# A change to a kernel

A Trainium2 kernel in Tile. Each change is traced through the code before it is run; then its result is given, and at the end why.

## The inputs

From the reference program:

~~~python
D_MODEL = 1024
BATCH = 1
SEQ = 1024
DEPTH = 1
CHUNK = 64
MIX_WIDTH = D_MODEL
RET_WIDTH = MIX_WIDTH // 2
RWKV_WIDTH = MIX_WIDTH - RET_WIDTH
RET_HEADS = 4
RET_HEAD_DIM = RET_WIDTH // RET_HEADS
RWKV_HEAD_DIM = 64
RWKV_HEADS = RWKV_WIDTH // RWKV_HEAD_DIM
DECAY_LORA = 64
AAA_LORA = 64
GATE_LORA = 128
RWKV_COLS = 3 * RWKV_WIDTH + DECAY_LORA + AAA_LORA + GATE_LORA
IN_COLS = 4 * RET_WIDTH + RWKV_COLS
N_GROUPS = 4
EXPERTS_PER_GROUP = 8
N_EXPERTS = N_GROUPS * EXPERTS_PER_GROUP
TOP_K = 2
D_EXPERT = 512
MOE_BLOCK = 128
ROPE_BASE = 10000.0
NORM_EPS = 1e-6
RET_GN_EPS = 1e-5
RWKV_GN_EPS = 64e-5
MLA_HEADS = 8
MLA_Q_LORA = 256
MLA_KV_LORA = 128
MLA_NOPE_DIM = 64
MLA_ROPE_DIM = 32
MLA_V_DIM = 64
ROPE_THETA = 10000.0
Q_BLOCK = 128
SC_DIM = 256
SC_WIDTH = 3
SSD_HEADS = 4
SSD_HEAD_DIM = 64
SSD_GROUPS = 2
SSD_STATE = 128
SSD_CONV_WIDTH = 4
SSD_CHUNK = 128
FFN_DIM = 2816
FFN_CONV_WIDTH = 3
MLA_QK_DIM = MLA_NOPE_DIM + MLA_ROPE_DIM
D_IN = sum(IN_WIDTHS)
def setup_inputs(seed=0):
    out = dict(first_inputs(seed))
    for name, value in second_inputs(seed + 1).items():
        if name != "x":
            out[name + "_2"] = value
    return out
def setup_inputs(seed=0):
    import zlib
    import numpy as np
    out = dict(_drawn_inputs(seed))
    spreads = {}
    factors = {'rwkv_k_k': 2.984,
     'b_route_group': 3.036,
     'norm_mix_post_2': 3.482,
     'norm_ffn_pre_2': 3.415,
     'norm_ffn_post_2': 17.771,
     'mla_q_norm_2': 8.0,
     'mla_kv_norm_2': 8.0,
     'ssd_conv_b_2': 3.513,
     'ssd_d_2': 49.375,
     'ssd_norm_2': 23.698,
     'ffn_conv_b_2': 3.478}
    for name, (base, spread) in spreads.items():
        noise = np.random.default_rng([zlib.crc32(name.encode()), seed]).standard_normal(out[name].shape)
        drawn = base * np.exp(spread * noise) if base else spread * noise
        out[name] = __import__('jax').numpy.asarray(drawn.astype(out[name].dtype))
    for name, factor in factors.items():
        out[name] = (out[name] * factor).astype(out[name].dtype)
    return out
~~~

## The kernel

This version passes the check below. Parts that the changes do not touch are left out, as marked.

~~~python
import math
from contextlib import ExitStack
import numpy as np
import concourse.bacc as bacc
import concourse.bass as bass
import concourse.tile as tile
from concourse import mybir
from concourse.bass_utils import run_bass_kernel_spmd
from concourse.masks import make_identity
F32 = mybir.dt.float32
F32R = mybir.dt.float32r
BF = mybir.dt.bfloat16
# ... lines 13 to 17 left out
P = 128
D = 1024
S = 1024
# ... lines 21 to 23 left out
def rsqrt(K, out, x):
    K.nc.gpsimd.tensor_tensor(out, x, K.mhalf.to_broadcast(list(x.shape)), op=OP.pow)
# ... lines 26 to 32 left out
    def __call__(self, name, bufs=1, space=None):
# ... lines 34 to 58 left out
        self.slots, self.n = [], 0
# ... lines 60 to 62 left out
    def tile(self, shape, dt, name, bufs):
        p, n = self.slots[self.n % bufs]
        self.n += 1
        return p.tile(shape, dt, name=name, bufs=n)
# ... lines 67 to 70 left out
def host1(i):
# ... lines 72 to 81 left out
    up = np.block([[f["rwkv_w_up"][0], pad], [pad, f["rwkv_a_up"][0]]])
    o["lora_up"] = np.ascontiguousarray(up.reshape(P, 2, 4, P).transpose(2, 0, 1, 3)).reshape(4, P, 256)
# ... lines 84 to 115 left out
    o["final_gain"] = f["final_norm_gain"].reshape(1, D)
# ... lines 117 to 119 left out
FD, FB = 2816, 22
QC = {"pre": 0, "qn": 8, "kvn": 10, "sc": 11, "cw": 17, "cb": 41, "sn": 47, "fpre": 49, "fw": 57, "fb": 189}
NQC = 233
def host2(i):
# ... lines 124 to 136 left out
    hd = [np.concatenate([nope[:, :, h], rp[:, :, h], sw[:, :, h]] if h % 2 == 0 else
                         [rp[:, :, h], sw[:, :, h], nope[:, :, h]], axis=-1) for h in range(8)]
    o["w2_q"] = np.ascontiguousarray(np.stack(hd, axis=2).reshape(2, P, 1024).transpose(1, 0, 2)).reshape(P, 2048)
# ... lines 140 to 150 left out
    o["mix_post"], o["ffn_post"] = f["norm_mix_post"], f["norm_ffn_post"]
    o["w2_out"] = f["w_out"][0]
    o["ffn_up"] = np.ascontiguousarray(f["ffn_w_up"][0].reshape(8, P, 2 * FB, P).transpose(2, 1, 0, 3)).reshape(2 * FB, P, 1024)
    o["ffn_down"] = f["ffn_w_down"][0]
    return o
HD, C = 64, 64
NB, NJ = 2, 2
# ... lines 158 to 162 left out
def row_scale(K, pool, sums, n, eps, name, engine=None):
    m = pool.tile(list(sums.shape), F32, name=name + "_m")
    (engine or K.nc.vector).tensor_scalar(m, sums, 1.0 / n, eps, op0=OP.mult, op1=OP.add)
    r = pool.tile(list(sums.shape), F32, name=name + "_r")
    rsqrt(K, r, m)
    return r
def split_in(nc, pool, raw, bufs, name="w"):
    hi = pool.tile(list(raw.shape), F32R, name=name + "hi", bufs=bufs)
# ... lines 171 to 174 left out
def split_w(nc, pool, raw, bufs, name="w"):
    hi = pool.tile(list(raw.shape), F32R, name=name + "hi", bufs=bufs)
    lo = pool.tile(list(raw.shape), F32R, name=name + "lo", bufs=bufs)
# ... lines 178 to 180 left out
def row_sums(nc, pool, rows, name="ss", junk="junk", bufs=1):
    ss = pool.tile([P, len(rows)], F32, name=name)
    for i, x in enumerate(rows):
        nc.scalar.activation(pool.tile([P, D], F32, name=junk, bufs=bufs), x, AF.Square, accum_out=ss[:, i:i + 1])
    return ss
def normed_T(nc, tc, K, load, gains, xhi, xlo, pool, ps, G=2, between=lambda q: None, scales=None, xbufs=4,
             names=("junk", "xn"), behind=None):
    V = nc.vector
    scales = scales or (lambda rows: row_scale(K, pool, row_sums(nc, pool, rows, junk=names[0], bufs=xbufs if names[0] == names[1] else 1), D, EPS, "nr"))
    for q in range(NT // G):
        with ExitStack() as ctx:
            if q and behind:
                ctx.enter_context(tc.issue_after(behind[-1].ins))
            rows = load(range(G * q, G * q + G))
        r = scales(rows)
        xn = []
        for i in range(G):
            y = pool.tile([P, D], F32, name=names[1], bufs=xbufs)
# ... lines 199 to 204 left out
        s = slice(q * G * P, (q + 1) * G * P)
# ... lines 206 to 216 left out
def scaled_T(nc, K, tiles, xhi, xlo, pool, ps, then=lambda t: None):
    for t, (x, r) in enumerate(tiles):
        s = slice(t * P, (t + 1) * P)
        dg = pool.tile([P, P], F32, name="diag")
        nc.vector.tensor_scalar(dg, K.ident, r, None, op0=OP.mult)
# ... lines 222 to 236 left out
    def tile(self, shape, dt, name):
        self.n += 1
        t = self.bank[:, self.n % 2, 0:math.prod(shape[1:])]
        ax = "abc"[:len(shape) - 1]
        return t.rearrange("p (%s) -> p %s" % (" ".join(ax), " ".join(ax)), **dict(zip(ax, shape[1:])))
def mixers1(tc, K, a, mixd, after):
    nc = tc.nc
    V, A, G = nc.vector, nc.scalar, nc.gpsimd
# ... lines 245 to 268 left out
    with tc.tile_pool(name="m1n", bufs=2) as np_, tc.tile_pool(name="m1p", bufs=2, space=PSUM) as ps:
        def load(t):
            x = np_.tile([P, D], F32, name="x", bufs=8)
            nc.sync.dma_start(x, a["x"][t * P:(t + 1) * P])
            return x
        normed_T(nc, tc, K, lambda ts: [load(t) for t in ts], pc[:, 0:8], xhi, xlo, np_, ps, between=lambda q: ws.ahead(2))
# ... lines 275 to 308 left out
    G.affine_select(eye16, eye16, pattern=[[1, 16], [-1, 16]], compare_op=OP.is_equal, fill=0.0, base=0,
                    channel_multiplier=0)
    rkvd = K.dr.tile([14, P, S], F32, name="rkvd")
    vd = K.dr.tile([4, P, 2 * S], F32, name="vd")
    lasts = cp.tile([P, 14], F32, name="lasts")
    def rows_of(b, hf):
        hi, lo = split_w(nc, ww, ws.get(), 4)
        s = slice(hf * 512, (hf + 1) * 512)
# ... lines 317 to 350 left out
    def retention(h):
# ... lines 352 to 358 left out
        for t in range(NT):
# ... lines 360 to 364 left out
            ts_ = slice(t * P, (t + 1) * P)
            p = pj.tile([P, 512], F32, name="pj")
            for k in range(8):
                hi, lo = w[k // 2]
                cs = slice((k % 2) * 512, (k % 2 + 1) * 512)
# ... lines 370 to 433 left out
    def factors(g, q, lup):
        T5 = lambda name, bufs=1: tp.tile([P, NB, T], F32, name=name, bufs=bufs)
        ts_ = slice(q * T, (q + 1) * T)
# ... lines 437 to 462 left out
        for b in range(NB):
            hp = NB * g + b
            A.activation(L[:, b], p[:, 0, b], AF.Tanh, scale=0.5, bias=dc[:, 14 + hp:15 + hp])
            A.activation(tha[:, b], p[:, 1, b], AF.Tanh, scale=0.5, bias=dc[:, 18 + hp:19 + hp])
# ... lines 467 to 489 left out
        for b in range(NB):
            hp = NB * g + b
            A.activation(kp[:, b], tha[:, b], AF.Identity, scale=dc[:, 26 + hp:27 + hp], bias=dc[:, 22 + hp:23 + hp])
            V.scalar_tensor_tensor(kk[:, b], k[:, b], col("kk", hp), p[:, b], op0=OP.mult, op1=OP.mult)
        G.tensor_tensor(kp, kp, k, op=OP.mult)
# ... lines 495 to 500 left out
        for c in range(NC):
            for h in range(2):
                nc.tensor.matmul(p[hs[h], c:c + 1], c4(r)[hs[h], c], K.ones_col[hs[h]], start=True, stop=True)
        bon = lp.tile([P, NC], F32, name="bon")
        V.tensor_copy(bon, p)
        V.scalar_tensor_tensor(kk, tha, 1.0, kk, op0=OP.add, op1=OP.mult)
        BK = tp.tile([P, NC, 2, C], F32, name="BK")
        for h in range(2):
            V.scalar_tensor_tensor(BK[hs[h], :, h, :], c4(kk)[hs[h]], 0.5, c4(L)[hs[h]], op0=OP.mult, op1=OP.mult)
            G.tensor_tensor(BK[hs[h], :, 1 - h, :], c4(kp)[hs[h]], c4(L)[hs[h]], op=OP.mult)
# ... lines 511 to 514 left out
        for c in range(NC):
            for h in range(2):
                nc.tensor.matmul(ps2[h][:, c, :], BK[hs[h], c], AR[hs[h], c], start=True, stop=True)
# ... lines 518 to 521 left out
        for c in range(NC):
            for h in range(2):
                o = hs[1 - h]
                nc.tensor.matmul(p[hs[h], c, :], GR[o, c, h, 0, :], UV[o, c, h, :], start=True, stop=True)
# ... lines 526 to 533 left out
    Q = [slice(32 * q, 32 * q + 32) for q in range(4)]
    hs = [slice(64 * h, 64 * h + 64) for h in range(2)]
# ... lines 536 to 599 left out
    def chain(f, XT, S0):
# ... lines 601 to 612 left out
        for j in range(NJ):
            zs = gv[:, j]
            if not none or j:
# ... lines 616 to 618 left out
                for b in range(NB):
                    for h in range(2):
                        nc.tensor.matmul(z[hs[h], b], f["AR"][hs[h], b * NJ + j, 0, :], St[j][hs[h], b, :],
# ... lines 622 to 624 left out
            for b in range(NB):
                for h in range(2):
                    nc.tensor.matmul(u[hs[h], b], XT[hs[h], b * NJ + j, :], gv[hs[h], j, b], start=True, stop=True)
            V.tensor_copy(UV[hs[0], j, :, 0], u[hs[0]])
            A.activation(UV[hs[1], j, :, 1], u[hs[1]], AF.Copy)
            s = pch.tile([P, NB, C], F32, name="ch")
            for b in range(NB):
                for h in range(2):
                    c = b * NJ + j
                    nc.tensor.matmul(s[hs[h], b], f["BKt"][:, c, 64 * h:64 * h + 64], f["UV"][:, c, h, :],
# ... lines 635 to 642 left out
    def post(g, q, f, lup, St):
        ts_ = slice(q * T, (q + 1) * T)
# ... lines 645 to 647 left out
        for c in range(NC):
            b, j = divmod(c, NJ)
            for h in range(2):
                nc.tensor.matmul(yp[hs[h], c, :], f["AR"][hs[h], c, 1, :], St[j][hs[h], b, :], start=(c == 0), stop=False,
                                 skip_group_check=True)
        for c in range(NC):
            for h in range(2):
                nc.tensor.matmul(yp[hs[h], c, :], f["GR"][:, c, h, 1, :], f["UV"][:, c, h, :], start=False, stop=(c == NC - 1),
                                 skip_group_check=True)
        m = lp.tile([P, NC], F32, name="ym")
        V.tensor_reduce(m, yp, axis=AX.X, op=OP.add)
# ... lines 659 to 664 left out
        V.tensor_reduce(vr, sq, axis=AX.X, op=OP.add)
# ... lines 666 to 671 left out
        G.tensor_tensor(y, y, sq, op=OP.add)
        gp = pi.tile([P, NB, 2, C], F32, name="pi")
        for b in range(NB):
            for h in range(2):
                for j in range(NJ):
                    nc.tensor.matmul(gp[hs[j], b, h], lup[:, b, 256 + 64 * h:320 + 64 * h], sg[:, j * C:(j + 1) * C],
                                     start=True, stop=True)
        gt = tp.tile([P, NB, 2, C], F32, name="ysq")
        A.activation(gt, gp, AF.Copy)
# ... lines 681 to 686 left out
        for j in range(NJ):
            t0 = q * T + j * C
            nc.sync.dma_start(mixd[b:b + NB, :, t0:t0 + C].rearrange("b (h d) t -> d b h t", h=2), gt[hs[j]])
    NQ, NG = S // T, 4 // NB
# ... lines 691 to 704 left out
    def stage1(s):
        g, q = divmod(s, NQ)
        if q == 0:
            lup = lp.tile([P, NB, 384], F32, name="lup", bufs=2)
            for b in range(NB):
                hp = NB * g + b
                nc.sync.dma_start(lup[:, b, 0:256], a["lora_up"][hp])
                nc.sync.dma_start(lup[:, b, 256:384], a["g_up"][:, hp * 128:(hp + 1) * 128])
# ... lines 713 to 722 left out
        with tc.high_priority(offset=PRI):
# ... lines 724 to 744 left out
class Out1:
    def __init__(self, tc, K, a, mixd):
        self.tc, self.K, self.a, self.mixd = tc, K, a, mixd
        self.s_h, self.s_w = Scope(tc, "right"), Scope(tc, "right")
        self.n = 0
    def begin(self):
        nc, a = self.tc.nc, self.a
        self.h = [self.s_h("h%d" % t).tile([P, D], F32, name="h") for t in range(NT)]
        wp = self.s_w("o1w")
        self.whi = wp.tile([P, 8, D], F32R, name="whi")
        self.wlo = wp.tile([P, 8, D], F32R, name="wlo")
# ... lines 756 to 762 left out
    def product(self, t, pp, name):
# ... lines 764 to 767 left out
        load = nc.sync.dma_start(m, self.mixd[:, :, t * P:(t + 1) * P].rearrange("c p t -> p c t"))
        if t >= NT - 3:
            with self.tc.issue_after(load.ins):
# ... lines 771 to 774 left out
        for c in range(2):
            cs = slice(c * 512, (c + 1) * 512)
# ... lines 777 to 786 left out
    def rest(self, xnd, xd, lg, wst):
        tc, nc, K, a = self.tc, self.tc.nc, self.K, self.a
        V, A, G = nc.vector, nc.scalar, nc.gpsimd
        self.wst = wst
        with ExitStack() as ctx:
# ... lines 792 to 800 left out
            g2 = cp.tile([P, D], F32, name="g2")
            nc.sync.dma_start(g2, a["norm2"].to_broadcast([P, D]))
# ... lines 803 to 806 left out
            br = cp.tile([P, 36], F32, name="br")
            nc.sync.dma_start(br, a["b_route"].to_broadcast([P, 36]))
            V.tensor_tensor(wr, wr, g2c[:, :, None].to_broadcast([P, 8, 36]), op=OP.mult)
            def route(t):
# ... lines 811 to 822 left out
                xn = rp.tile([P, D], F32, name="xn")
                A.activation(xn, h, AF.Square, accum_out=ss)
                r = row_scale(K, rp, ss, D, EPS, "n2")
# ... lines 826 to 830 left out
            todo = list(range(NT))
# ... lines 832 to 839 left out
            self.s_h.close()
            return more_weights(tc, wst, self.stored.ins)
NE, NG, EPG, DE = 32, 4, 8, 512
MPRI = 200
SLOTS = 96
# ... lines 845 to 868 left out
def moe(tc, K, a, xn, lg, w12, yd, wst, s_m, then):
# ... lines 870 to 875 left out
    V = nc.vector
# ... lines 877 to 883 left out
        V.tensor_reduce(mx, src, axis=AX.X, op=OP.max)
# ... lines 885 to 888 left out
        V.tensor_reduce(m, e, axis=AX.X, op=OP.max)
# ... lines 890 to 892 left out
    ge, gs, gp = tl([NT, NG], "ge"), tl([NT], "gs"), tl([NT], "gp")
# ... lines 894 to 908 left out
    C = tl([NT, NE], "C", BF)
# ... lines 910 to 945 left out
        V.tensor_scalar(f, pt, 0.0, 8192.0, op0=OP.is_equal, op1=OP.mult)
        V.scalar_tensor_tensor(out_s, pt, -1.0, f, op0=OP.add, op1=OP.add)
        V.tensor_scalar(out_g, out_s, 1, None, op0=OP.logical_shift_right)
# ... lines 949 to 954 left out
    V.tensor_reduce(gs, ge, axis=AX.X, op=OP.add)
    V.reciprocal(gp, gs)
    V.tensor_sub(e2, v2, v1)
    nc.scalar.activation(e2, e2, AF.Exp)
    V.tensor_scalar(wsum, e2, 1.0, None, op0=OP.add)
    V.reciprocal(wsum, wsum)
    V.tensor_mul(w12[:, :, 0], wsum, gp)
    V.tensor_mul(w12[:, :, 1], w12[:, :, 0], e2)
    mx = tl([1], "mxc")
    V.tensor_reduce(mx, cnt, axis=AX.X, op=OP.max)
    over_i = K.keep.tile([P, 1], I32, name="over_i")
    V.tensor_scalar(over_i, mx, float(SLOTS), None, op0=OP.is_gt)
# ... lines 967 to 971 left out
    def expert(xg, idx_g, idx_s, get, nye, last=False):
# ... lines 973 to 1001 left out
        def up():
# ... lines 1003 to 1015 left out
            hd = act.tile([SLOTS, 512], F32, name="hd", bufs=1)
            with tc.high_priority(offset=MPRI):
                nc.scalar.activation(hd, pg, AF.Silu)
                V.tensor_mul(hd, hd, pu)
            st["h"] = hd
        def down():
            p = ps.tile([P, 4, SLOTS], F32, name="mtr")
            for k in range(4):
                nc.tensor.transpose(p[:, k, :], st["h"][:, k::4], K.ident[:SLOTS, :SLOTS])
            hhi, hlo = (act.tile([P, 7, SLOTS], F32R, name="x" + n)[:, 0:4] if last else
                        act.tile([P, 4, SLOTS], F32R, name="h" + n, bufs=1) for n in ("hi", "lo"))
            with tc.high_priority(offset=MPRI):
                nc.scalar.activation(hhi, p, AF.Copy)
                V.tensor_sub(hlo, p, hhi.bitcast(F32))
            py = ps.tile([SLOTS, 1024], F32, name="py", bufs=1)
            for k in range(4):
                hi, lo = split("d", k)
                for c in range(2):
                    mm3(nc, py[:, c * 512:(c + 1) * 512], hhi[:, k, :], hlo[:, k, :],
                        hi[:, c * 512:(c + 1) * 512], lo[:, c * 512:(c + 1) * 512], k == 0, k == 3)
            y = act.tile([SLOTS, D], F32, name="ye", bufs=nye)
            if last:
                V.tensor_copy(y[:, 0:512], py[:, 0:512])
                nc.scalar.activation(y[:, 512:], py[:, 512:], AF.Copy)
            else:
                nc.scalar.activation(y, py, AF.Copy)
            return nc.gpsimd.indirect_dma_start(
                out=yd, out_offset=bass.IndirectOffsetOnAxis(ap=idx_s, axis=0), in_=y, in_offset=None,
                bounds_check=2 * S - 1, oob_is_err=False)
        return gather, xT, up, down
    NX = 2
    xgs = [act.tile([SLOTS, D], F32, name="xg%d" % i, bufs=1) for i in range(NX)]
# ... lines 1048 to 1074 left out
    with tc.If(over > 0):
# ... lines 1076 to 1091 left out
        V.tensor_reduce(nbs, nbf, axis=AX.X, op=OP.add)
        V.tensor_copy(nb, nbs)
        xg = act.tile([SLOTS, D], F32, name="xgo")
# ... lines 1095 to 1122 left out
    V, A = nc.vector, nc.scalar
# ... lines 1124 to 1133 left out
    V.tensor_scalar(n, n, 12582912.0, None, op0=OP.add)
    V.tensor_scalar(n, n, 12582912.0, None, op0=OP.subtract)
# ... lines 1136 to 1157 left out
    V = nc.vector
    e, s, s2, q = (t[:, i] for i in range(4))
    V.scalar_tensor_tensor(e, x, -1.0, x, op0=OP.mult, op1=OP.min)
    nc.scalar.activation(e, e, AF.Exp)
    V.tensor_scalar(s, e, 2.0, None, op0=OP.add)
# ... lines 1163 to 1170 left out
    V.tensor_scalar(e, x, 0.0, None, op0=OP.max)
    V.scalar_tensor_tensor(out, q, 2.0, e, op0=OP.mult, op1=OP.add)
ROWS = 4
def first_loads(tc, a, xd, pc):
# ... lines 1175 to 1186 left out
    fg = p.tile([P, D], F32, name="fg")
    tc.nc.sync.dma_start(fg, a["final_gain"].to_broadcast([P, D]))
    h = [p.tile([P, D], F32, name="h%d" % t) for t in range(ROWS)]
# ... lines 1190 to 1192 left out
def block2(tc, K, a, w12, yd, xd, out, wt, fg, h, s_f):
    nc = tc.nc
    V, A, G = nc.vector, nc.scalar, nc.gpsimd
# ... lines 1196 to 1206 left out
    G.memset(cs[64:128, 1], 1.0)
    yss = qp.tile([P, NT], F32, name="yss")
    xp = s_x("m2x")
    xhi = xp.tile([P, 8, S], F32R, name="xhi")
    xlo = xp.tile([P, 8, S], F32R, name="xlo")
    pj = s_t("m2pj", 4, PSUM)
    up = s_t("m2ut")
    tm0 = up.tile([P, NT, 452], F32, name="tm0")
    ssq = up.tile([P, NT, 2], F32, name="ssq")
    w0 = wt
    ss1 = cp.tile([P, NT], F32, name="ss1")
    with tc.tile_pool(name="m2n", bufs=2) as np_, tc.tile_pool(name="m2np", bufs=2, space=PSUM) as ps:
        def rows(t):
            y = np_.tile([P, 2, D], F32, name="yc", bufs=4)
            src = yd[t * 256:(t + 1) * 256].rearrange("(p k) d -> p k d", k=2)
            for c in ((slice(0, 1), slice(1, 2)) if t == 0 else (slice(0, 2),)):
                nc.sync.dma_start(y[:, c], src[:, c])
            if t < ROWS:
                x = h[t]
            else:
                x = np_.tile([P, D], F32, name="h", bufs=NT - ROWS)
                nc.sync.dma_start(x, xd[t * P:(t + 1) * P])
            for k in range(2):
                V.scalar_tensor_tensor(x, y[:, k], w12[:, t, k:k + 1], x, op0=OP.mult, op1=OP.add)
            junk = lambda: np_.tile([P, D], F32, name="junk", bufs=1)
            A.activation(junk(), x, AF.Square, accum_out=ss1[:, t:t + 1])
            u = y[:, 0]
            (G if t > 1 else V).tensor_tensor(u, x, fg, op=OP.mult)
            ss2 = np_.tile([P, 1], F32, name="ss2")
            A.activation(junk(), u, AF.Square, accum_out=ss2)
            nc.sync.dma_start(xd[t * P:(t + 1) * P], u)
            m = np_.tile([P, 1], F32, name="m12")
            G.tensor_scalar(m, ss1[:, t:t + 1], EPS / D, EPS * EPS, op0=OP.mult, op1=OP.add)
            G.tensor_scalar(ss2, ss2, 1.0 / D, None, op0=OP.mult)
            G.tensor_tensor(m, m, ss2, op=OP.add)
            r = np_.tile([P, 1], F32, name="r12")
            rsqrt(K, r, m)
            return u, r
        def by_token(t):
            ts_ = slice(t * P, (t + 1) * P)
            p = pj.tile([P, 452], F32, name="pj")
            for k in range(8):
                mm3(nc, p, xhi[:, k, ts_], xlo[:, k, ts_], *w0[k], k == 0, k == 7)
            A.activation(tm0[:, t], p, AF.Copy)
            junk = up.tile([P, 384], F32, name="junk")
            A.activation(junk[:, 0:256], tm0[:, t, 0:256], AF.Square, accum_out=ssq[:, t, 0:1])
            A.activation(junk[:, 256:384], tm0[:, t, 256:384], AF.Square, accum_out=ssq[:, t, 1:2])
        scaled_T(nc, K, (rows(t) for t in range(NT)), xhi, xlo, np_, ps, by_token)
    r1 = row_scale(K, cp, ss1, D, EPS, "fn")
    s_f.close()
    s_v = Scope(tc, "right")
    y_cs = s_v("m2v").tile([P, 4, S], F32, name="y_cs")
    y_cv, y_sd = y_cs[:, 0:2], y_cs[:, 2:4]
    ty = s_v("m2y").tile([P, 4 * S], F32, name="tm_y")
    tm = ty[:, 0:NT * 452].rearrange("p (t c) -> p t c", c=452)
    y_at = ty.rearrange("p (k s) -> p k s", k=4)
    s_s = Scope(tc, "right")
    zz = y_sd
    sp = s_s("m2s")
    s_w = Scope(tc, "right")
    wraw = s_w("m2wr")
    ws = Stream(wraw, [([P, 1024], lambda t, b=b: nc.sync.dma_start(t, a["w2_cm"][b])) for b in range(14)], 2, "wc")
    wspl = Ring(wraw, 1)
    ws.ahead(2)
    xbc = [sp.tile([P, S], F32, name="xbc%d" % i) for i in range(6)]
    V.tensor_scalar(ssq[:, :, 0], ssq[:, :, 0], 0.5, None, op0=OP.mult)
    rl = row_scale(K, up, ssq, 128, EPS, "rl")
    V.tensor_copy(tm[:, :, 384:452], tm0[:, :, 384:452])
    for t in range(NT):
        V.tensor_scalar(tm[:, t, 0:256], tm0[:, t, 0:256], rl[:, t, 0:1], None, op0=OP.mult)
        V.tensor_scalar(tm[:, t, 256:384], tm0[:, t, 256:384], rl[:, t, 1:2], None, op0=OP.mult)
    s_t.close()
# ... lines 1279 to 1303 stand in the diff
        hi, lo = wspl.tiles([([P, 1024], "wchi"), ([P, 1024], "wclo")], F32R, 2)
        A.activation(hi, w, AF.Copy)
        V.tensor_sub(lo, w, hi.bitcast(F32))
        for hf in range(2):
            p = pj.tile([P, 512], F32, name="pj")
            for k in range(8):
                mm3(nc, p, hi[:, k * P:(k + 1) * P], lo[:, k * P:(k + 1) * P],
                    xhi[:, k, hf * 512:(hf + 1) * 512], xlo[:, k, hf * 512:(hf + 1) * 512], k == 0, k == 7)
            yield p
    ones = sp.tile([P, P], F32, name="ones")
    V.memset(ones, 1.0)
    tri = sp.tile([P, P], F32, name="tri")
    G.affine_select(tri, ones, pattern=[[1, P]], compare_op=OP.is_ge, fill=0.0, base=0, channel_multiplier=-1)
    aft = sp.tile([P, P], F32, name="aft")
    G.affine_select(aft, ones, pattern=[[-1, P]], compare_op=OP.is_gt, fill=0.0, base=0, channel_multiplier=1)
    dt = sp.tile([P, NT, 4], F32, name="dt")
    adt = sp.tile([P, NT, 4], F32, name="adt")
    ae = sp.tile([P, 4], F32, name="ae")
    dec = sp.tile([P, 3, NT, 4], F32, name="dec")
    def decays(ps):
        V.tensor_tensor(adt, tm[:, :, 448:452], srow[:, 0:1, :].to_broadcast([P, NT, 4]), op=OP.add)
        softplus(nc, xbc[4][:, 0:16 * NT].rearrange("p (i t h) -> p i t h", i=4, t=NT), dt, adt)
        A.activation(ae, srow[:, 1, :], AF.Exp)
        V.scalar_tensor_tensor(adt, dt, -1.0, ae[:, None, :].to_broadcast([P, NT, 4]), op0=OP.mult, op1=OP.mult)
        p = ps.tile([P, 512], F32, name="tr")[:, 0:12 * NT].rearrange("p (i c) -> p i c", i=3)
        for i, m in enumerate((tri, aft, ones)):
            nc.tensor.matmul(p[:, i, :], m, adt.rearrange("p t h -> p (t h)"), start=True, stop=True)
        A.activation(dec.rearrange("p i t h -> p i (t h)"), p, AF.Exp)
    def padded():
        u = up.tile([P, S + 4], F32, name="cu")
        G.memset(u[:, 0:4], 0.0)
        return u
    for j in range(6):
        u = padded()
        for hf, p in enumerate(block()):
            A.activation(u[:, 4 + hf * 512:4 + (hf + 1) * 512], p, AF.Copy)
        b = (j + 2) % 6
        tap = lambda i: half[:, 6 * i + b:6 * i + b + 1]
        y = up.tile([P, S], F32, name="cy")
        A.activation(y, u[:, 4:], AF.Identity, scale=tap(3), bias=half[:, 24 + b:25 + b])
        for i in (2, 1, 0):
            V.scalar_tensor_tensor(y, u[:, 1 + i:1 + i + S], tap(i), y, op0=OP.mult, op1=OP.add)
        th = up.tile([P, S], F32, name="cth", bufs=1)
        A.activation(th, y, AF.Tanh)
        V.scalar_tensor_tensor(xbc[j], th, 1.0, y, op0=OP.add, op1=OP.mult)
        if j == 1:
            with tc.tile_pool(name="m2rt", bufs=1) as rt, tc.tile_pool(name="m2rp", bufs=2, space=PSUM) as ps:
                rope_table(nc, K, a, rt, ps, cs[:, 0], cs[:, 1], xbc[5])
                decays(ps)
    def others():
        for j in range(2):
            for hf, p in enumerate(block()):
                A.activation(zz[:, j, hf * 512:(hf + 1) * 512], p, AF.Copy)
                yield
        for j in range(2):
            tap = lambda i: pc[:, QC["sc"] + 2 * i + j:QC["sc"] + 2 * i + j + 1]
            c = up.tile([P, S], F32, name="cth", bufs=1)
            for hf, p in enumerate(block()):
                A.activation(c[:, hf * 512:(hf + 1) * 512], p, AF.Copy)
                yield
            u = padded()
            for hf, p in enumerate(block()):
                V.tensor_mul(u[:, 4 + hf * 512:4 + (hf + 1) * 512], p, c[:, hf * 512:(hf + 1) * 512])
                yield
            y = up.tile([P, S], F32, name="cy")
            A.activation(y, u[:, 4:], AF.Copy, scale=tap(2))
            for i in (1, 0):
                V.scalar_tensor_tensor(y, u[:, 2 + i:2 + i + S], tap(i), y, op0=OP.mult, op1=OP.add)
            for hf, p in enumerate(block()):
                s = slice(hf * 512, (hf + 1) * 512)
                V.tensor_mul(y_cv[:, j, s], p, y[:, s])
                yield
    s_d = Scope(tc)
# ... lines 1377 to 1383 left out
    def ssd(c):
        s = slice(c * P, (c + 1) * P)
# ... lines 1386 to 1412 left out
        py = pu.tile([P, 2, 256], F32, name="pu")
# ... lines 1414 to 1443 left out
        V.scalar_tensor_tensor(zt, zt, 1.0, zr, op0=OP.add, op1=OP.mult)
# ... lines 1445 to 1462 left out
    s_h, s_l, s_k, s_t = Scope(tc, "right"), Scope(tc, "right"), Scope(tc), Scope(tc)
    kp = s_k("m2k")
    vt = kp.tile([P, NT, 512], F32, name="vt")
    kq = [s_h("m2h").tile([P, 8, S], F32R, name="kq0"), kp.tile([P, 8, S], F32R, name="kq1")]
# ... lines 1467 to 1487 left out
    def latents(i):
        c = (0, 128, 256, 320)[i]
        for q in range(2):
# ... lines 1491 to 1493 left out
            s = slice(q * 512, (q + 1) * 512)
# ... lines 1495 to 1500 left out
    def rope_keys(hf):
        s = slice(hf * 512, (hf + 1) * 512)
        p = pu.tile([P, 512], F32, name="pu")
        nc.tensor.matmul(p, sel[64:128], krT[64:128, s], start=True, stop=True)
        for x, r in enumerate((slice(64, 128), slice(0, 64))):
# ... lines 1506 to 1508 left out
    def rope_copy(hf):
        s = slice(hf * 512, (hf + 1) * 512)
        for x, r in enumerate((slice(64, 128), slice(0, 64))):
            G.tensor_copy(kq[1][r, 2 * x:2 * x + 2, s], kq[0][r, 2 * x:2 * x + 2, s])
    def up_k(i, hf, pu):
        s = slice(hf * 512, (hf + 1) * 512)
        p = pu.tile([P, 512], F32, name="pu")
        c = slice(i * 128, (i + 1) * 128)
        mm3(nc, p, wk[0][:, c], wk[1][:, c], lhi[2][:, s], llo[2][:, s], True, True)
        for x, r in enumerate((slice(0, 64), slice(64, 128))):
# ... lines 1519 to 1521 left out
    def up_v(t):
        s = slice(t * P, (t + 1) * P)
# ... lines 1524 to 1526 left out
    def queries(hd, hf, pu):
        c = slice(hd * 128, (hd + 1) * 128)
        s = slice(hf * 512, (hf + 1) * 512)
# ... lines 1530 to 1533 left out
        V.tensor_mul(q, p, cs[:, hd % 2, s])
        hi, lo = (kq[hd // 2 % 2][:, 4 + 2 * (hd % 2) + j, s] for j in range(2))
# ... lines 1536 to 1557 left out
    V.tensor_scalar(ysr, ysr, 0.5, None, op0=OP.mult)
# ... lines 1559 to 1566 left out
    G.affine_select(neg, neg, pattern=[[-1, P]], compare_op=OP.is_ge, fill=-1.0e30, base=0, channel_multiplier=1)
# ... lines 1568 to 1575 left out
    def scores(qb, hd):
        n = (qb + 1) * P
        kh, kl, qh, ql = (kq[hd // 2 % 2][:, 2 * (hd % 2) + j] for j in (0, 1, 4, 5))
        qs = slice(qb * P, n)
# ... lines 1580 to 1591 left out
        live[qb, hd] = pr
    def values(n, qb, i):
        hds = (2 * i, 2 * i + 1)
        prs = [live.pop((qb, hd)) for hd in hds]
        o = pO[:, n % 4]
        for c in range(0, qb + 1, 4):
# ... lines 1598 to 1609 left out
            for j in range(m):
                k = c + j
                for x, hd in enumerate(hds):
                    nc.tensor.matmul(o[64 * x:64 * x + 64], vt[:, k, hd * 64:(hd + 1) * 64], ts[x][:, j], start=(k == 0), stop=(k == qb))
# ... lines 1614 to 1617 left out
    def out_weights(k):
        for c in range(2):
            raw = rw.tile([P, 512], F32, name="wo")
            s = slice(c * 512, (c + 1) * 512)
# ... lines 1622 to 1626 left out
    for hd in range(2):
        scores(0, hd)
    for n, (qb, i) in enumerate(jobs):
# ... lines 1630 to 1641 left out
        if wo is None and i > 1 and not work:
            s_l.close()
            s_w, s_r = Scope(tc, "right"), Scope(tc, "right")
            w4 = s_w("m2wo").tile([P, 8, S], F32R, name="wo")
            rw = s_r("m2wr", 4)
# ... lines 1647 to 1653 left out
    s_r.close()
# ... lines 1655 to 1660 left out
    order = [0, 1, FB, FB + 1] + [b + FB * i for b in range(2, FB) for i in range(2)]
    up = [([P, 1024], lambda t, b=b: nc.sync.dma_start(t, a["ffn_up"][b])) for b in order]
    ws = Stream(wraw, up, 4, "wf")
# ... lines 1664 to 1667 left out
    gpost = rp.tile([P, D], F32, name="gpost", bufs=1)
    nc.sync.dma_start(gpost, a["mix_post"].to_broadcast([P, D]))
    def post(parts, gain, x, pool):
        m = pool.tile([P, D], F32, name="mix", bufs=1)
        ss = pool.tile([P, 2], F32, name="mss")
        for c, p in enumerate(parts):
            s = slice(c * 512, (c + 1) * 512)
# ... lines 1675 to 1677 left out
        r = row_scale(K, pool, ss[:, 0:1], D, EPS, "mr")
        V.scalar_tensor_tensor(x, m, r, x, op0=OP.mult, op1=OP.add)
        return m
    def mixed(t):
        s = slice(t * P, (t + 1) * P)
        x2 = rp.tile([P, D], F32, name="x2")
# ... lines 1684 to 1690 left out
            V.tensor_sub(lo, y[:, :, s], hi.bitcast(F32))
            ys.append((hi, lo))
        parts = []
        for c in range(2):
            cs_ = slice(c * 512, (c + 1) * 512)
            p = po.tile([P, 512], F32, name="po")
            for k in range(8):
                hi, lo = ys[k // 4]
                last[0] = mm3(nc, p, hi[:, k % 4], lo[:, k % 4], wo[k][0][:, cs_], wo[k][1][:, cs_], k == 0, k == 7)
            parts.append(p)
        m = post(parts, gpost, x2, rp)
        G.dma_start(xd[s], x2)
        ss = rp.tile([P, 1], F32, name="xss")
        A.activation(m, x2, AF.Square, accum_out=ss)
        return x2, row_scale(K, rp, ss, D, EPS, "xr")
    raw = {"t1": y_at[:, :, 0:512], "t4": y_cs[:, :, 0:512], "x22": y_at[:, :, 512:], "t3": y_cs[:, :, 512:]}
    pre = pc[:, QC["fpre"]:QC["fpre"] + 8]
    def weights(b):
        def parts(x):
            hi, lo = wp.tiles([([P, 512], "wfhi"), ([P, 512], "wflo")], F32R, len(wp.slots))
            A.activation(hi, x, AF.Copy)
            V.tensor_sub(lo, x, hi.bitcast(F32))
            return hi, lo
        w = ws.take(1)[0]
        a11, a12 = w[:, 0:512], w[:, 512:1024]
        yield parts(a11)
        yield parts(a12)
        w = ws.take(1)[0]
        a21, a22 = w[:, 0:512], w[:, 512:1024]
        s1, s2, s3, s4 = (up.tile([P, 512], F32, name="ws%d" % i) for i in range(1, 5))
        V.tensor_add(s1, a21, a22)
        V.tensor_sub(s2, s1, a11)
        yield parts(s2)
        V.tensor_sub(s3, a11, a21)
        yield parts(s3)
        yield parts(s1)
        V.tensor_sub(s4, a12, s2)
        yield parts(s4)
        yield parts(a22)
    class Pair:
        def __init__(self, b):
            self.b, self.w = b, weights(b)
            self.a = pj.tile([P, 512], F32, name="pa")
        def product(self, p, x, first):
            hi, lo = next(self.w)
            xh, xl = X[x]
            for k in range(4):
                s = slice(k * P, (k + 1) * P)
                for i, (l, r) in enumerate(((hi[:, s], xl), (lo[:, s], xh), (hi[:, s], xh))):
                    nc.tensor.matmul(p, l, r[:, k], start=first and k == 0 and i == 0, stop=k == 3 and i == 2, skip_group_check=True)
        def kept(self, n):
            s = up.tile([P, 512], F32, name=n)
            A.activation(s, self.a, AF.Copy)
            return s
        def one_two(self):
            self.product(self.a, "x11", True)
            self.e = pj.tile([P, 512], F32, name="pe")
            self.product(self.e, "x21", True)
        def one(self):
            self.product(self.a, "x11", True)
            self.s1 = self.kept("s1")
        def two(self):
            self.e = pj.tile([P, 512], F32, name="pe")
            self.product(self.e, "x21", True)
        def sum_one_two(self):
            self.c = [up.tile([P, S], F32, name="c%d" % i) for i in range(2)]
            V.tensor_add(self.c[0][:, 0:512], self.e, self.s1)
        def six(self):
            self.product(self.a, "t2", False)
            self.s2 = self.kept("s2")
        def seven(self):
            self.d = pd.tile([P, 512], F32, name="pd")
# ... lines 1763 to 1769 stand in the diff
            A.activation(self.c[0][:, 512:], self.a, AF.Copy)
            g = self.conv(0)
            A.activation(g, g, AF.Silu)
            self.product(self.d, "t4", False)
            V.tensor_add(self.c[1][:, 0:512], self.d, self.s2)
            y = self.conv(1)
            V.tensor_mul(y, g, y)
            G.dma_start(hd[self.b], y)
        def conv(self, i):
            b, c = self.b + FB * i, self.c[i]
            tap = lambda i: pc[:, QC["fw"] + 44 * i + b:QC["fw"] + 44 * i + b + 1]
            y = up.tile([P, S], F32, name="y%d" % i)
            A.activation(y, c, AF.Identity, scale=tap(2), bias=pc[:, QC["fb"] + b:QC["fb"] + b + 1])
            for n in (1, 2):
                V.scalar_tensor_tensor(y[:, n:], c[:, 0:S - n], tap(2 - n), y[:, n:], op0=OP.mult, op1=OP.add)
            return y
    pairs, last = [], [None]
    def early(b):
        pairs.append(Pair(b))
        pairs[b].one_two()
    def split_x(n, x, s):
        hi, lo = (y[:, :, s] for y in X[n])
        A.activation(hi, x, AF.Copy)
        V.tensor_sub(lo, x, hi.bitcast(F32))
    for t in range(NT):
        x, r = mixed(t)
        if t == NT - 1:
            with tc.issue_after(last[0].ins):
                early(0)
        dg = rp.tile([P, P], F32, name="diag")
        V.tensor_scalar(dg, K.ident, r, None, op0=OP.mult)
        s = slice(t % 4 * P, (t % 4 + 1) * P)
        new = []
        for q in range(2):
            p = pn.tile([P, 4, P], F32, name="tr")
            for j in range(4):
                k = 4 * q + j
                nc.tensor.matmul(p[:, j], x[:, k * P:(k + 1) * P], dg, start=True, stop=True)
            y = raw[("t1", "t4")[q] if t < 4 else "x22"][:, :, s] if t < 4 or q else rp.tile([P, 4, P], F32, name="xq0", bufs=1)
            V.tensor_tensor(y, p, pre[:, 4 * q:4 * q + 4, None].to_broadcast([P, 4, P]), op=OP.mult)
            if t < 4:
                split_x(("x11", "x21")[q], y, s)
            elif not q:
                V.tensor_sub(raw["t1"][:, :, s], y, raw["t1"][:, :, s])
            new.append(y)
        if t >= 4:
            x12, x22 = new
            t1, t3, t4 = (raw[n][:, :, s] for n in ("t1", "t3", "t4"))
            t2 = rp.tile([P, 4, P], F32, name="xq1", bufs=1)
            V.tensor_sub(t2, x22, t1)
            split_x("t2", t2, s)
            V.tensor_sub(t3, x22, x12)
            V.tensor_sub(t4, t4, t2)
    with tc.issue_after(last[0].ins):
        early(1)
    s_p.close()
    s_w.close()
    s_h.close()
    s_t = Scope(tc)
    tp = s_t("ft")
    X.update({n: [tp.tile([P, 4, 512], F32R, name=n + s) for s in ("hi", "lo")] for n in ("t3", "t1", "x22", "t4")})
    up = s_t("fu")
    pd = s_c("fpj1", 2, PSUM)
    px = s_c("fpj2", 2, PSUM)
    hd = [K.dr.tile([P, S], F32, name="hdn%d" % b) for b in range(FB)]
    def split_sum(n):
        for k in range(0, 4, 2):
# ... lines 1837 to 1862 stand in the diff
    bs = Stream(bring, [([P, 512], f) for f in bl], 4, "br")
# ... lines 1864 to 1869 stand in the diff
        hh, hl, wh, wl = wdp.tiles([([P, 512], n) for n in ("hh", "hl", "wdhi", "wdlo")], F32R, KL + 1)
        for y, hi, lo in ((x, hh, hl), (w, wh, wl)):
            A.activation(hi, y, AF.Copy)
            V.tensor_sub(lo, y, hi.bitcast(F32))
        return (hh, hl), (wh, wl)
    for b in range(FB):
        if b > 1:
            pairs[b].two()
        if b:
            pairs[b].sum_one_two()
            pairs[b].six()
            pairs[b].seven()
            pairs[b].five()
        if b == FB - 1:
            part0 = both(hs.take(1)[0], bs.take(1)[0])
        if 1 < b + 1 < FB:
            pairs.append(Pair(b + 1))
# ... lines 1887 to 1892 stand in the diff
    s_r.close()
    s_t.close()
    s_u.close()
    s_x.close()
    wdp.add(s_c("fdw1", KL), KL)
    hring.add(s_c("fhr1"), 6)
    bring.add(s_c("fbr1"), 2)
    dp, rp = s_c("fds"), s_c("fdo")
# ... lines 1901 to 1907 stand in the diff
        return st.take(n)
    def down(bank, first, value, then=None):
        def block(k):
            x = value(k)
            return part0 if k == 0 and value is plain1 else both(x, load(bs)[0])
        def products(k, i, h, w):
            s = slice(i * P, (i + 1) * P)
            for n, (l, r) in enumerate(((h[0], w[1]), (h[1], w[0]), (h[0], w[0]))):
                nc.tensor.matmul(bank[i], l[:, s], r, start=first and k == 0 and n == 0, stop=k == HB - 1 and n == 2, skip_group_check=True)
        n = HB - KL if then else HB
        for k in range(n):
            h, w = block(k)
            for i in range(4):
                products(k, i, h, w)
        last = [block(k) for k in range(n, HB)]
        for i in range(4) if then else ():
            for k, (h, w) in zip(range(n, HB), last):
# ... lines 1925 to 1942 stand in the diff
        V.tensor_sub(x, x, S2[k])
        return x
    def rows(t):
        x = rp.tile([P, D], F32, name="fx", bufs=5)
        nc.sync.dma_start(x, xd[t * P:(t + 1) * P])
        return x, [None, None], rp.tile([P, 2], F32, name="mss", bufs=5)
    def half_row(st, c, p, room=None):
        x, m, ss = st
        m[c] = p if room is None else room
        A.activation(rp.tile([P, 512], F32, name="mjunk", bufs=2), p, AF.Square, accum_out=ss[:, c:c + 1])
        V.tensor_mul(m[c], p, gp[:, c * 512:(c + 1) * 512])
    def finish(t, st):
        x, m, ss = st
        with tc.high_priority(offset=20):
            V.tensor_add(ss[:, 0:1], ss[:, 0:1], ss[:, 1:2])
            r = row_scale(K, rp, ss[:, 0:1], D, EPS, "mr")
        for c in range(2):
# ... lines 1960 to 1974 stand in the diff
    down(bankA, False, lambda k: S1[k])
    for i in range(4):
        A.activation(o22[:, i], bankA[i], AF.Copy)
        V.tensor_add(o22[:, i], o22[:, i], bankB[i])
    down(bankB, False, lambda k: load(hs)[0])
    for i in range(4):
        V.tensor_add(o21[:, i], o21[:, i], bankB[i])
    for i in range(4):
        st = rows(4 + i)
        half_row(st, 0, o21[:, i])
        half_row(st, 1, o22[:, i])
        finish(4 + i, st)
    sts = [rows(i) for i in range(4)]
    for i, st in enumerate(sts):
        half_row(st, 0, o11[:, i])
    def end(i):
        with tc.high_priority(offset=20):
            half_row(sts[i], 1, bankA[i], rp.tile([P, 512], F32, name="mix", bufs=2))
        finish(i, sts[i])
    down(bankA, False, rest, end)
    s_h.close()
    s_c.close()
class Consts:
    pass
def build(nc, a, out):
    with tile.TileContext(nc, schedule_with_timeline_sim=True) as tc, tc.tile_pool(name="cst", bufs=1) as cst, \
            tc.tile_pool(name="dr", bufs=1, space=bass.MemoryType.DRAM) as dr:
        K = Consts()
        K.cst, K.nc = cst, nc
        K.mhalf = cst.tile([P, 1], F32, name="mhalf")
        nc.gpsimd.memset(K.mhalf, -0.5)
        K.log_g = log_g()
        K.ident = cst.tile([P, P], F32, name="ident")
        make_identity(nc, K.ident)
        K.pc2 = cst.tile([P, NQC], F32, name="pc2")
        nc.sync.dma_start(K.pc2, a["pc2"])
        K.ones_col = cst.tile([P, 1], F32, name="ones_col")
        nc.vector.memset(K.ones_col, 1.0)
        K.ones_bf = cst.tile([P, P], BF, name="ones_bf")
        nc.vector.memset(K.ones_bf, 1.0)
        K.before_bf = cst.tile([P, P], BF, name="before_bf")
        nc.gpsimd.affine_select(K.before_bf, K.ones_bf, pattern=[[1, P]], compare_op=OP.is_gt, fill=0.0, base=0,
                                channel_multiplier=-1)
        K.blk256 = cst.tile([P, NT], F32, name="blk256")
        nc.gpsimd.iota(K.blk256, pattern=[[256, NT]], base=0, channel_multiplier=0,
                       allow_small_or_imprecise_dtypes=True)
        xnd = dr.tile([S, D], F32, name="xnd")
        yd = dr.tile([2 * S, D], F32, name="yd")
        xd = dr.tile([S, D], F32, name="xd")
        K.dr = dr
        mixd = dr.tile([8, P, S], F32, name="mixd")
        s_k = Scope(tc)
        w12 = cst.tile([P, NT, 2], F32, name="w12")
        o1 = Out1(tc, K, a, mixd)
        mixers1(tc, K, a, mixd, o1.early)
        K.keep = s_k("keep")
        lg = K.keep.tile([P, NT, 36], F32, name="lgt")
        s_e = Scope(tc)
        wst = expert_weights(nc, a, s_e("mearly"))
        s_m = o1.rest(xnd, xd, lg, wst)
        first = []
        moe(tc, K, a, xnd, lg, w12, yd, wst, s_m, lambda: first.append(first_loads(tc, a, xd, K.pc2)))
        s_e.close()
        s_k.close()
        block2(tc, K, a, w12, yd, xd, out, *first[0])
def kernel(**inputs):
    arrays = host1(inputs)
    arrays.update(host2(inputs))
    nc = bacc.Bacc("TRN2", target_bir_lowering=False, num_devices=1)
    a = {n: nc.dram_tensor(n, v.shape, mybir.dt.from_np(v.dtype), kind="ExternalInput").ap() for n, v in arrays.items()}
    out = nc.dram_tensor("out", (S, D), F32, kind="ExternalOutput").ap()
    build(nc, a, out)
    res = run_bass_kernel_spmd(nc, [arrays], core_ids=[0]).results[0]
    return np.asarray(res["out"]).reshape(1, S, D)
~~~

## The check

Each version is built for the chip and then run in the instruction-level simulator with its race detector on. The run must end, and the outputs must be finite and agree with the reference within bounds. A version can fail by a data race, a semaphore race, a deadlock, NaN or inf, wrong values, a read of memory that it has not written, or a refusal by the build. The simulator fills memory that was never written with NaN and refuses most reads of bytes that still belong to an earlier tile. Tile gives a tile its slot at its first write; tiles of one tag take their slots in the order in which the code first writes them, while other ready work may be reordered; a deadlock over slots is found when the kernel is built. The race detector takes semaphore waits and drains, with what follows from them, as order. Queue order serves between TensorE's matmuls and transposes, except in the row-tile case below; on another engine it does not order a compute instruction's write after an earlier compute instruction's read, whatever the distance. It also counts as data races, when nothing orders them, two engines on one PSUM bank and 32-partition quadrant, reads included; two matmuls from different row tiles of one tiling mode into one bank and quadrant; and two Pool instructions in which different Q7 cores both read or both write the same 16 partitions, the cores being counted from each operand's start partition. A wait on an engine's compute instruction covers its earlier compute instructions. Most reads of SBUF or PSUM bytes last written under another tensor's name are refused, padding included.

## Change 1, to the kernel above

~~~diff
--- before.py
+++ after.py
@@ -1279,25 +1279,7 @@
     wspl.add(s_w("m2ws"), 1)
     up = s_x("m2u", 2)
     pj = s_x("m2pk", 3, PSUM)
-    HB = FB // 2
-    td = [K.dr.tile([P, 4, 512], F32, name="td%d" % k) for k in range(HB)]
-    wd = a["ffn_down"].rearrange("(k p) (c n) -> k p c n", p=P, c=2)
-    def weight_sums(u):
-        k, s = u // 2, slice(u % 2 * 256, (u % 2 + 1) * 256)
-        t = up.tile([P, 4, 256], F32, name="tq", bufs=1)
-        for r in range(2):
-            nc.sync.dma_start(t[:, 2 * r:2 * r + 2], wd[k + HB * r][:, :, s])
-        b11, b12, b21, b22 = (t[:, i] for i in range(4))
-        V.tensor_sub(b11, b12, b11)
-        V.tensor_sub(b12, b22, b12)
-        V.tensor_sub(b22, b22, b11)
-        V.tensor_sub(b21, b21, b22)
-        nc.gpsimd.dma_start(td[k][:, :, s], t)
-    units = list(range(2 * HB))
     def block():
-        for u in units[:2]:
-            weight_sums(u)
-        del units[:2]
         w = ws.get()
         wk = w.rearrange("p (k c) -> p k c", k=8)
         G.tensor_tensor(wk, wk, pc[:, 0:8, None].to_broadcast([P, 8, P]), op=OP.mult)
@@ -1763,7 +1745,7 @@
             self.product(self.d, "t3", True)
         def five(self):
             self.product(self.a, "t1", False)
-            s4 = self.kept("s4")
+            s4 = self.kept("s1")
             V.tensor_add(self.c[1][:, 512:], self.d, s4)
         def three_four(self):
             self.product(self.a, "x22", False)
@@ -1837,26 +1819,40 @@
             hi, lo = (y[:, k:k + 2] for y in X[n])
             A.activation(hi, raw[n][:, k:k + 2], AF.Copy)
             V.tensor_sub(lo, raw[n][:, k:k + 2], hi.bitcast(F32))
-    for p in pairs:
-        p.s1 = p.kept("s1")
-        if not p.b:
-            p.sum_one_two()
+    pairs[0].s1 = pairs[0].kept("s1")
+    pairs[0].sum_one_two()
     pairs[0].six()
     split_sum("t3")
     pairs[0].seven()
     split_sum("t1")
     pairs[0].five()
+    pairs[1].s1 = pairs[1].kept("s1")
     split_sum("x22")
     split_sum("t4")
     s_v.close()
     s_h = Scope(tc, "right")
+    hp = s_h("fh")
+    HB = FB // 2
+    td = [K.dr.tile([P, 4, 512], F32, name="td%d" % k) for k in range(HB)]
+    wd = a["ffn_down"].rearrange("(k p) (c n) -> k p c n", p=P, c=2)
+    def weight_sums(u):
+        k, s = u // 2, slice(u % 2 * 256, (u % 2 + 1) * 256)
+        t = tqp.tile([P, 4, 256], F32, name="tq")
+        for r in range(2):
+            nc.sync.dma_start(t[:, 2 * r:2 * r + 2], wd[k + HB * r][:, :, s])
+        b11, b12, b21, b22 = (t[:, i] for i in range(4))
+        V.tensor_sub(b11, b12, b11)
+        V.tensor_sub(b12, b22, b12)
+        V.tensor_sub(b22, b22, b11)
+        V.tensor_sub(b21, b21, b22)
+        nc.gpsimd.dma_start(td[k][:, :, s], t)
     T1, T3, T4, T2 = range(4)
     H = lambda k, r: lambda t: nc.sync.dma_start(t, hd[k][:, r * 512:(r + 1) * 512])
     W = lambda k, c: lambda t: nc.sync.dma_start(t, wd[k][:, c])
     T = lambda k, i: lambda t: nc.sync.dma_start(t, td[k][:, i])
     ks = range(HB)
-    hl = [H(0, 0)] + [H(k, 0) for k in ks] + [H(k + HB, r) for k in ks for r in range(2)]
-    hl += [H(k + HB, 1) for k in ks] * 2 + [H(k + HB, 0) for k in ks]
+    hl = [H(k, 0) for k in ks] + [H(*x) for k in ks for x in ((k + HB, 0), (k, 0))]
+    hl += [H(k + HB, 1) for k in ks] * 3 + [H(k + HB, 0) for k in ks]
     bl = [W(k, 0) for k in ks] + [W(k + HB, 0) for k in ks] + [T(k, i) for i in (T2, T3, T1, T4) for k in ks] + [W(k + HB, 1) for k in ks]
     hring, bring, wdp = Ring(s_h("fhr"), 2), Ring(s_h("fbr"), 2), Ring(s_h("fdw"), 1)
     hs = Stream(hring, [([P, 512], f) for f in hl], 8, "hr")
@@ -1864,6 +1860,7 @@
     wraw.add(s_h("fwr1"), 1)
     ws.ahead(4)
     s_r = Scope(tc, "right")
+    tqp = s_r("ftq", 2)
     wp.add(s_r("fw1"), FW2)
     KL = 4
     def both(x, w):
@@ -1887,6 +1884,7 @@
             pairs[b + 1].one()
         pairs[b].three_four()
         ws.ahead(5 if b == 0 else 2 * b + 6)
+        weight_sums(b)
         if b == HB + 1:
             hs.ahead(2)
             bs.ahead(2)
@@ -1901,7 +1899,7 @@
     S1, S2, S3 = ([dp.tile([P, 512], F32, name="s%d_%d" % (i, k)) for k in range(HB)] for i in (1, 2, 3))
     o11, o21, o22 = (dp.tile([P, 4, 512], F32, name=n) for n in ("o11", "o21", "o22"))
     gp = dp.tile([P, D], F32, name="fgp")
-    nc.sync.dma_start(gp, a["ffn_post"].to_broadcast([P, D]))
+    nc.gpsimd.dma_start(gp, a["ffn_post"].to_broadcast([P, D]))
     bankA, bankB = ([q.tile([P, 512], F32, name=n) for q, n in z for _ in range(2)] for z in (((px, "px"), (pj, "pe")), ((pj, "pa"), (pd, "pd"))))
     def load(st, n=1):
         st.ahead(st.n + st.depth)
@@ -1925,18 +1923,17 @@
                 products(k, i, h, w)
             then(i)
     def plain1(k):
-        if k < HB - 2:
-            H(k + 2, 1)(S1[k + 2])
-        a11 = load(hs)[0]
+        G.dma_start(S1[k], hd[k][:, 512:])
+        return load(hs)[0] if k else None
+    def plain2(k):
+        a12, a11 = load(hs, 2)
         V.tensor_sub(S3[k], a11, S1[k])
-        return a11
-    def plain2(k):
-        a12, a22 = load(hs, 2)
-        V.tensor_sub(S2[k], a22, S3[k])
         return a12
+    def second(k):
+        V.tensor_sub(S2[k], load(hs)[0], S3[k])
+        return S2[k]
     def diff(k):
-        a22 = load(hs)[0]
-        V.tensor_add(S1[k], S1[k], a22)
+        V.tensor_add(S1[k], S1[k], load(hs)[0])
         return S3[k]
     def rest(k):
         x = load(hs)[0]
@@ -1960,15 +1957,13 @@
             s = slice(c * 512, (c + 1) * 512)
             V.scalar_tensor_tensor(x[:, s], m[c], r, x[:, s], op0=OP.mult, op1=OP.add)
             nc.sync.dma_start(out[t * P:(t + 1) * P, s], x[:, s])
-    for k in range(2):
-        H(k, 1)(S1[k])
     down(bankA, True, plain1)
     for i in range(4):
         A.activation(o11[:, i], bankA[i], AF.Copy)
     down(bankB, True, plain2)
     for i in range(4):
         V.tensor_add(o11[:, i], o11[:, i], bankB[i])
-    down(bankA, False, lambda k: S2[k])
+    down(bankA, False, second)
     for i in range(4):
         A.activation(o21[:, i], bankA[i], AF.Copy)
     down(bankB, True, diff)
~~~

### Trace

1. The hunks, in order.
- H1: removes `HB`, `td`, `wd`, `weight_sums`, the SBUF tag `tq` in `m2u`, and their calls from `block()`.
- H2: `five()` keeps its copy under tag `s1`, no longer `s4`.
- H3: `pairs[1].kept("s1")` moves behind `pairs[0].five()`. Adds pool `fh`. `td`, `wd` and `weight_sums` are redefined here on pool `tqp`.
- H4: new order of the stream list `hl`.
- H5: pool `ftq`, 2 bufs, tile [128, 4, 256] fp32, in `s_r`.
- H6: `weight_sums(b)` on every trip of the FFN loop.
- H7: `gp` is loaded from the GpSimd queue.
- H8: `plain1` and `plain2` rewritten, `second` added, `diff` inlined.
- H9: the early loads of `S1[0]`, `S1[1]` go; the third `down` uses `second`.

2. H1. Does anything between use the removed names? The printed lines use `HB`, `td` and `wd` only after H3 redefines them. The removed block wrote only `tq` and `td`, so no other tile loses a wait.

3. H2 and H3: can tag `s1` block? `up = s_t("fu")` and `__call__(self, name, bufs=1, ...)` give one slot per tag. Writes in code order:
- pair 0 `s1`: read once, by `V.tensor_add(self.c[0][:, 0:512], self.e, self.s1)` in `sum_one_two`, then free.
- pair 0 `s4`, now tag `s1`: read by `V.tensor_add(self.c[1][:, 512:], self.d, s4)` in the same `five()`. That add needs `c1`, whose slot pair 0 takes first, and `d` from `seven()`.
- pair 1 `s1`: written next, read in trip b=1.
The move in H3 matters here: had pair 1 kept `s1` before pair 0's `five()`, `s4` would wait on a read in trip 1. The new order removes that wait.

4. The loop, by trip.
- b=0: only `three_four()` of pair 0; `1 < b + 1` is false.
- b=1: `sum_one_two` reads pair 1's `s1` and needs slot `c0`, which pair 0's `conv(0)` freed in trip 0. `five()` writes and reads `s4`. `pairs[2].one()` then writes `s1`.
- b=10: `sum_one_two` frees `s1`, `five()` uses it, `pairs[11].one()` takes it.
- b=21: no next pair.
Every reader of a tile of the tag stands before the next writer in code. The values hold too: `pairs[1].a` is touched by no matmul between `early(1)` and `six()` in trip 1, so the later copy is still the `x11` product. No cycle forms on this tag.

5. H6: is `td` filled before it is read? b = 0..21 gives u = 0..21, k = 0..10, and both 256-column halves, the same 22 units as before. `HB + 1` = 12, so `bs.ahead(2)` in trip 12 issues the first entries of `bl`, `W(0, 0)` and `W(1, 0)`, straight from `ffn_down`. `bs.take(1)` in trip 21 takes entry 0. The `T` entries start at index 22. `load` runs `st.ahead(st.n + st.depth)` with depth 4, so index 22 is traced during the second `down`, after the loop. All `td` writes come earlier in code, and `td` are pool tiles of `K.dr`, so Tile sets the write-to-read waits. The arithmetic in `weight_sums` is unchanged, in SBUF on VectorE with both inputs from partition 0.

6. H4 with H8: does the stream match its consumers? The new `hl` has 11 + 22 + 33 + 11 = 77 entries.
- Down 1: `part0 = both(hs.take(1)[0], ...)` takes entry 0, `H(0, 0)`. `plain1(0)` returns `None`, and `part0 if k == 0 and value is plain1` never uses it. k = 1..10 take entries 1..10, `H(k, 0)` = a11. Total 11.
- Down 2: pairs `(k + HB, 0), (k, 0)` unpack as `a12, a11`; entries 11..32. `S3[k] = a11 - S1[k]` with `S1[k]` still a21, as before.
- Down 3: `second` takes entries 33..43, a22, and forms `S2[k] = a22 - S3[k]`, the old expression.
- Down 4: `diff` takes 44..54, a22: `S1[k] = a21 + a22`, returns `S3[k]`.
- Down 5 uses `S1[k]` and loads nothing.
- Down 6: entries 55..65, a22.
- Down 7: `rest` takes 66..76, a12, minus `S2[k]`.
Sum 77. The old list counted 1 + 11 + 22 + 22 + 11 = 67, with consumers 1 + 11 + 22 + 11 + 11 + 11 = 67. Both agree, and each product gets the operand it had. `bl` is unchanged.

7. Who writes `S1`, `S2`, `S3` first? `G.dma_start(S1[k], hd[k][:, 512:])` runs for k = 0..10, also at k = 0, since `x = value(k)` is called before the `part0` choice. `hd[k]` is written by `G.dma_start(hd[self.b], y)`. The Trainium skill, DMA: Bandwidth & Descriptors, says that a shared queue does not order two DMAs, so the order must come from a wait; Tile emits it from the access history of the tile `hd[k]`. `S3` is written in down 2 and read in downs 3 and 4; `S2` is written in down 3 and read in downs 3 and 7. Both sides of the DMA are fp32, DRAM to SBUF, legal for that queue.

8. Ring slots of `hs`. Before the loop ends the ring has 2 slots, and `hs.ahead(2)` loads entries 0 and 1: now `hd[0]` and `hd[1]`, both written by trip 12. Entry 1 is held until `plain1(1)`, as the old entry 1 was held until `plain1(0)`; no further `hs` load is traced before `hring.add(s_c("fhr1"), 6)`. With 8 slots, `plain2` holds two tiles: `a11` is freed by the subtraction, `a12` by `both`. The old `plain2` also took two. The bodies of `Stream.ahead` and `take` are left out.

9. H7. `a["ffn_post"].to_broadcast([P, D])` into a [128, 1024] fp32 tile: a repeated source, no cast, 128 rows of 4 KiB. The same skill page allows a source to repeat. `gp` is first read in `half_row`, long after, under Tile's wait.

10. H3 and H5: space and scopes. `ftq` adds 2 × 4 × 256 × 4 = 8192 bytes per partition during the FFN loop. Dropping tag `s4` frees 512 × 4 = 2048. Net growth 6144 bytes. It is opened after `s_v.close()`, which frees `y_cs` and `tm_y`, 16 KiB each, but `fhr`, `fbr`, `fdw`, `fwr1` and `fw1` share that room, and `FW2` is left out, so the total cannot be formed. `ftq` and `fw1` both belong to `s_r`, closed by `s_r.close()` after the last `weight_sums(21)`. `hp = s_h("fh")` opens a pool with no tile in the printed lines; what the builder does with an empty pool the Trainium skill does not say. No PSUM pool changes.

11. Neighbours of the added work. Each `weight_sums(b)` puts two loads on the sync queue. The load for unit b needs the `tq` slot of unit b−2, freed by its GpSimd store, which depends only on its four subtractions. Those precede it in code and wait on nothing later, so the weight stream `ws` on that queue is delayed at most.

12. Weighing. No certain fault appears: tag `s1` has no cycle, the 77 entries match, and every new read has a writer. The open risks are a build refusal over the 6144 extra bytes or the empty pool, neither shown by the printed lines. The riskiest new access is `s4` sharing the single `s1` slot, closed by placing `pairs[1].s1 = pairs[1].kept("s1")` after `pairs[0].five()`. The forecast is a pass.

Verdict before the run: it passes the check (chance of passing: 72 in 100).

### Result

The version passed the check. It also gave the right result on a Trainium2 chip.

## Why change 1 passed

A near version deadlocked:

~~~text
DeadlockException: Deadlock detected!
Tile c0_21893 (needed by I-21895, InstTensorTensor from kernel.py::1739) is waiting for a slot of tag 'c0' (without tag= or offset=, a tile's tag is its name) of pool 'fu' (bufs=1); all of that tag's slots are held by c0_21719.
Tile wf_22026 (needed by I-22027, InstDMACopy from kernel.py::1644) is waiting for a slot of tag 'wf' (without tag= or offset=, a tile's tag is its name) of pool 'fwr1' (bufs=1); all of that tag's slots are held by wf_21829.
[cut]
~~~

From that version to this one:

~~~diff
--- before.py
+++ after.py
@@ -1820,8 +1820,6 @@
             A.activation(hi, raw[n][:, k:k + 2], AF.Copy)
             V.tensor_sub(lo, raw[n][:, k:k + 2], hi.bitcast(F32))
-    for p in pairs:
-        p.s1 = p.kept("s1")
-        if not p.b:
-            p.sum_one_two()
+    pairs[0].s1 = pairs[0].kept("s1")
+    pairs[0].sum_one_two()
     pairs[0].six()
     split_sum("t3")
@@ -1829,4 +1827,5 @@
     split_sum("t1")
     pairs[0].five()
+    pairs[1].s1 = pairs[1].kept("s1")
     split_sum("x22")
     split_sum("t4")
~~~

The weak place is tag `s1` of pool `fu`. `five()` now keeps its copy by `s4 = self.kept("s1")`, and the tag has one slot (the message prints `pool 'fu' (bufs=1)`). The deciding rule is Tile's: tiles of one tag are first written in the order the code writes them, and a slot is freed only after its readers.

The near version kept the loop `for p in pairs: p.s1 = p.kept("s1")`. Pair 1's `s1` then holds the slot before `pairs[0].five()`. Its only reader is trip 1's `V.tensor_add(self.c[0][:, 0:512], self.e, self.s1)`, which needs a new `c0`. That matches the message: `c0_21893`, needed by I-21895, waits for `c0_21719`, pair 0's tile, the only `c0` written before it. That tile is freed only after `three_four()` runs the `x22` product on `self.a` and `conv(0)` reads it. The product must follow the copy of `self.a` into `s4`, and that copy waits for the `s1` slot. The cycle closes. The printed part of the message does not name `s1`, so that link comes from the code; the `wf` wait is likely downstream.

The same loop was safe in the kernel before the change, because the copy had its own tag `s4`. Here `pairs[1].s1 = pairs[1].kept("s1")` stands after `pairs[0].five()`, so every `s1` tile is read before the next is written. The near version's deadlock was found at build, so no program resulted.

The trace in hindsight. The forecast was right. Step 3 decided it: it saw that keeping pair 1's `s1` early would make `s4` wait on a read in trip 1, though it did not follow the cycle through `c0`. The stream counts, 77 and 67, recount correctly.

Step 10 is right in "frees 512 × 4 = 2048. Net growth 6144 bytes". `weights()` still allocates `ws4` under its own name, so only the kept `s4` slot goes; that figure holds. 

Steps 6 and 8 rested on the left-out `Stream` bodies, step 3 on the left-out pool call, step 10 on `FW2`. The result settles both open doubts: the space fits and the pool `fh` is accepted.

To carry over. When a change puts a second tile under a tag with one slot, list the tag's writes in code order and check that each tile's reader needs no slot or accumulator that is freed only after the next write of that tag.
